# A change to a kernel

A Trainium2 kernel in raw Bass. Each change is traced through the code before it is run; then its result is given, and at the end why.

## The inputs

From the reference program:

~~~python
D_MODEL = 1024
BATCH = 1
SEQ = 256
DEPTH = 2
EPS = 1e-6
NEG_INF = -1e30
HEAD_DIM = 64
ATT_HEADS = 8
ATT_WIDTH = ATT_HEADS * HEAD_DIM
MOBA_BLOCK = 256
MOBA_TOPK = 3
MOBA_Q_CHUNK = 32
ROPE_THETA = 10000.0
CONV_WIDTH = 256
CONV_GROUPS = 4
CONV_KERNEL = 31
GLA_HEADS = 4
GLA_DK = 64
GLA_DV = 64
GLA_KWIDTH = GLA_HEADS * GLA_DK
GLA_VWIDTH = GLA_HEADS * GLA_DV
GLA_GATE_RANK = 16
GLA_TAU = 16.0
GLA_CHUNK = 64
MIX_WIDTH = ATT_WIDTH + CONV_WIDTH + GLA_VWIDTH
IN_WIDTH = 3 * ATT_WIDTH + 2 * CONV_WIDTH + 2 * GLA_KWIDTH + 2 * GLA_VWIDTH + GLA_GATE_RANK
D_FF = 2816
FFN_RES = 0.5
N_MOD = 9
DEPTH_2 = 4
N_MIXERS = 3
MEM_LEN = 256
DA_HEADS = 8
DA_QK_DIM = 64
DA_V_DIM = 2 * DA_QK_DIM
Q_BLOCK = 128
REL_BUCKETS = 32
REL_MAX_DIST = 128
HG_EXPAND = 128
HG_HEADS = D_MODEL // HG_EXPAND
HG_V_DIM = D_MODEL // HG_HEADS
HG_CHUNK = 64
SG_CHUNK = 128
SG_GROUPS = 8
SG_WIDTH = D_MODEL
SG_GROUP_DIM = SG_WIDTH // SG_GROUPS
CA_HEADS = 4
CA_HEAD_DIM = D_MODEL // CA_HEADS
def setup_inputs(seed=0):
    out = dict(first_inputs(seed))
    for name, value in second_inputs(seed + 1).items():
        if name != "x":
            out[name + "_2"] = value
    return out
def setup_inputs(seed=0):
    import zlib
    import numpy as np
    out = dict(_drawn_inputs(seed))
    spreads = {}
    factors = {'ffn1_norm': 2.807,
     'q_norm': 8.0,
     'k_norm': 8.0,
     'conv_b': 2.83,
     'conv_norm_g': 2.887,
     'conv_norm_b': 5.801,
     'gla_gate_b': 5.476,
     'gla_out_norm': 5.093,
     'ffn2_norm': 3.195,
     'norm_cross_2': 8.0,
     'norm_mem_2': 8.0,
     'norm_final_2': 2.819,
     'da_lk1_2': 3.573,
     'da_lk2_2': 6.297,
     'da_subln_2': 3.188,
     'hg_lower_bounds_2': 5.121,
     'hg_onorm_2': 6.033,
     'sg_vnorm_2': 8.0}
    for name, (base, spread) in spreads.items():
        noise = np.random.default_rng([zlib.crc32(name.encode()), seed]).standard_normal(out[name].shape)
        drawn = base * np.exp(spread * noise) if base else spread * noise
        out[name] = __import__('jax').numpy.asarray(drawn.astype(out[name].dtype))
    for name, factor in factors.items():
        out[name] = (out[name] * factor).astype(out[name].dtype)
    return out
~~~

## The kernel

This version passes the check below. Parts that the changes do not touch are left out, as marked.

~~~python
from contextlib import ExitStack
import numpy as np
import concourse.bass as bass
from concourse import mybir
F32 = mybir.dt.float32
F32R = mybir.dt.float32r
I32 = mybir.dt.int32
ALU = mybir.AluOpType
ACT = mybir.ActivationFunctionType
AX = mybir.AxisListType
P = 128
D = 1024
KT = D // P
S = 256
ST = S // P
DEPTH1 = 2
# ... lines 17 to 19 left out
HD = 64
EPS = 1e-6
NEG = -1e30
SLOTS = 4
UNIT = 2048
AHEAD = SLOTS - 1
N_MOD = 9
ADA_UNITS = N_MOD * D // 256
ADA_BUFS = 4
CONV_K = 31
TAU = 16.0
BUCKETS = 32
# ... lines 32 to 43 stand in the diff
        at, n = CONST[name]
        c[:a.shape[0], at:at + n] = a
# ... lines 46 to 49 left out
    rope = np.zeros((P, P))
# ... lines 51 to 81 left out
ROWS = {}
def _rows(tile, items):
    at = 0
    for name, n in items:
# ... lines 86 to 97 stand in the diff
                 pos=None, reads=None, modnorm=None, units=None, src=None, name=None, l=None, mixer=None,
                 uses=None, ada=None, last=None, gn=None, heads=None, masked=None, pairs=None, tree=None,
                 rope=None, j=None, layer=None, n=None, h=None, early=False, late=None, add=None, defer=None, turn=None, then=None):
        self.kind = kind
        self.i, self.gain, self.ready, self.bank = i, gain, ready, bank
        self.mod, self.source, self.free, self.pos = mod, source, free, pos
        self.reads, self.modnorm, self.units, self.src = reads, modnorm, units, src
        self.name, self.l, self.mixer, self.uses = name, l, mixer, uses
        self.ada, self.last, self.gn, self.heads = ada, last, gn, heads
        self.masked, self.pairs, self.tree, self.rope = masked, pairs, tree, rope
        self.j, self.layer, self.n, self.h, self.early, self.late = j, layer, n, h, early, late
        self.add, self.defer, self.turn, self.then = add, defer, turn, then
class Unit:
    def __init__(self, pos, slot, use, read, what, cols=256, token_major=False, bank=True):
        self.pos, self.slot, self.use, self.read, self.bank = pos, slot, use, read, bank
        self.what, self.cols, self.token_major = what, cols, token_major
class Plan:
    def __init__(self):
        self.stream = []
# ... lines 117 to 120 left out
    def unit(self, src, size, what, cols=256, token_major=False, bank=True):
# ... lines 122 to 135 left out
        st = Stage(kind="ffn", uses=list(self.uses), reads=list(self.reads), pos=len(self.stream))
        st.slots = [(s + i) % SLOTS for i in range(SLOTS)]
# ... lines 138 to 151 left out
def build(nc, a, out):
    ctx = ExitStack()
    with ctx:
        def sb(name, shape, dt=F32):
            return ctx.enter_context(nc.sbuf_tensor(name, shape, dt))
        def sem(name):
            return ctx.enter_context(nc.semaphore(name))
        raw = sb("raw", [P, SLOTS, UNIT])
# ... lines 160 to 167 left out
        glo = sb("glo", [P, 2, S], F32R)
        fhi = sb("fhi", [P, KT, S], F32R)
# ... lines 170 to 176 stand in the diff
        silu_c = sb("silu_c", [P, KT])
        taps = sb("taps", [P, DEPTH1, 2, CONV_K])
        rstd = sb("rstd", [P, 2, S])
        cs = sb("cs", [P, 2, S])
        gate_w = sb("gate_w", [P, DEPTH1, S])
        lower = sb("lower", [P, 2, KT])
        lam = sb("lam", [P, 16])
        stat = sb("stat", [P, 2, 16])
        W = sb("work", [P, 12860])
        ps = ctx.enter_context(nc.psum_tensor("ps", [P, 8, 512], F32))
        scratch = nc.dram_tensor("bias_rows", (P, 8, 384), F32, kind="Internal").ap()
        def const(name, rows=P):
            at, n = CONST[name]
            return con[0:rows, at:at + n]
        ident, ones, block = const("ident"), const("ones"), const("block")
        eps = const("eps")
        def col(name, i=0, n=1):
            tile, at = ROWS[name]
            return vec[:, VEC[tile] + at + i:VEC[tile] + at + i + n]
        def work(at, *dims):
            n = int(np.prod(dims))
            v = W[:, at:at + n]
            if len(dims) == 2:
                return v.rearrange("p (a b) -> p a b", a=dims[0])
            if len(dims) == 3:
                return v.rearrange("p (a b c) -> p a b c", a=dims[0], b=dims[1])
            return v
# ... lines 204 to 220 stand in the diff
        m_sq, m_rs = work(4608, 512), work(5120, 512)
        m_t, m_rope = work(5632, 2, 512), work(6656, 512)
# ... lines 223 to 241 left out
        hi_done = [sem(f"unit_hi{i}") for i in range(SLOTS)]
        lo_done = [sem(f"unit_lo{i}") for i in range(SLOTS)]
# ... lines 244 to 250 stand in the diff
            "ffn_hi ffn_lo ffn_scale x_new "
            "gn_sq gn_ss gn_ln gn_rs gn_out rope_mm rope_cos rope_done "
# ... lines 253 to 256 left out
        ada_landed = [sem(f"ada_landed{i}") for i in range(ADA_BUFS)]
        class Lane:
            def __init__(self, name, steps):
# ... lines 260 to 268 stand in the diff
        stages = plan.stages
        tally = dict.fromkeys("add defer norm modnorm ffn gn heads masked pairs tree rope project out diff".split(), 0)
# ... lines 271 to 274 left out
        def norm(name, i, ready, bank, mod=None, source=None):
            st = Stage(kind="norm", i=take("norm"), gain=(name, KT * i), ready=ready, bank=bank, mod=mod,
                       source=source, free=last_use[0], pos=len(plan.stream), reads=list(plan.reads),
                       modnorm=take("modnorm", mod is not None))
            stages.append(st)
            return st
        def project(name, units, src="h", l=0):
# ... lines 282 to 290 left out
        def ffn(w_in, w_out, mod=None, ada=None):
            st = plan.ffn(w_in, w_out)
            st.i, st.mod, st.ada = take("ffn"), mod, ada
            b = st.slots[1]
            last_use[0] = Unit(0, b, st.uses[b] + STEPS - 1, 0, None)
# ... lines 296 to 302 stand in the diff
            norm("ffn1_norm", l, ready, 2, mod=(l, 0))
            ready = ffn(a["ffn1_w_in"][l], a["ffn1_w_out"][l], mod=(l, 0), ada=((8, (4, 4) + 8 * (2,)), (52, 10 * (2,)))[l])
# ... lines 305 to 313 left out
            stages.append(Stage(kind="mix1", l=l, units=units, last=units[-1], gn=take("gn", 5), heads=take("heads", 8),
                                masked=take("masked", 8), pairs=take("pairs", 4), tree=take("tree"),
                                rope=take("rope", 4)))
# ... lines 317 to 319 left out
        for i in range(DEPTH2):
            wkv = a["ca_w_kv_2"][i]
            pos = len(plan.stream)
# ... lines 323 to 352 left out
            pos = len(plan.stream)
# ... lines 354 to 371 left out
        for st in stages:
# ... lines 373 to 376 left out
        for turn, st in enumerate(scaled_norms):
# ... lines 378 to 390 left out
        def split_ahead(split):
            at = [0]
            last = {}
            def ahead(pos, far=AHEAD):
                while at[0] < n_stream and at[0] <= pos + far:
                    s, use, _, size = plan.stream[at[0]]
                    if last.get(s, -1) >= max(pos, 0):
                        return
                    split(s, use, size)
                    last[s] = at[0]
                    at[0] += 1
            return ahead
        def tiles4(v, cols, keep=slice(None)):
            return v.rearrange("p (c t) -> p c t", t=cols)[:, keep, :]
        def ffn_pos(st, j):
            base = st.pos + 2 + 4 * (j - 1)
            return (st.pos, st.pos + 1, None, None) if j == 0 else (base, base + 1, base + 2, base + 3)
        def Lane_conv_s(l, k):
# ... lines 409 to 414 stand in the diff
            m = st.mixer
            if m.kind == "mix1":
# ... lines 417 to 428 left out
        def rows2(v):
            return v.rearrange("p (a b) -> p a b", a=2)
# ... lines 431 to 435 left out
        def _(sp):
            sent = [0]
            def load(semaphore, dst, src):
                sp.dma_start(dst, src).then_inc(semaphore, 16)
# ... lines 440 to 449 stand in the diff
                        sp.wait_ge(lo_done[s], use)
                    dst = raw[:, s, 0:size]
                    if size == D:
                        load(landed[s], dst, src)
                    else:
                        load(landed[s], dst.rearrange("p (k m) -> p k m", k=KT), src)
# ... lines 456 to 463 stand in the diff
                v = a[name]
                if len(v.shape) == 2:
                    v = v.rearrange("a b -> (a b)")
                return v.rearrange("(r c) -> r c", c=P)
# ... lines 468 to 485 stand in the diff
                    load(q["misc_in"], bias_rows[0:8, :], a["rel_bias_2"])
                    for n, name in enumerate(("da_lq1_2", "da_lk1_2", "da_lq2_2", "da_lk2_2")):
                        load(q["misc_in"], lam_in[:, n, :],
# ... lines 489 to 501 stand in the diff
                elif st.kind == "ffn":
                    stream(st.pos + 2)
                    if st.ada:
                        u, per = st.ada
                        stream(st.pos + 2 + 4)
                        if st.i:
                            sp.wait_ge(q["norm_lo"], 8 * (st.h + 1))
# ... lines 509 to 514 left out
                elif st.kind in ("project", "mix1", "out"):
                    if st.kind == "project" and st.name == "diff":
                        d = next(t for t in stages if t.kind == "diff" and t.units is st.units)
                        sp.wait_ge(q["ffn_lo"], STEPS * (3 + d.layer) + 1)
                        sp.wait_ge(q["bias_out"], 16)
# ... lines 520 to 527 left out
                elif st.kind == "final":
                    o = out.rearrange("o (t p) d -> p (o t) d", p=P)
                    for t in range(ST):
                        sp.wait_ge(q["final_c"], 4 * (t + 1))
                        load(q["out_done"], o[:, t:t + 1, :], tok[:, t:t + 1, :])
                    sp.wait_ge(q["out_done"], 16 * ST)
        @block_.gpsimd
        def _(pool):
            nc.gpsimd.memset(gate_w[96:128, :, :], 0.0).then_inc(q["pro_s"], 1)
            for s, use, _, size in plan.stream:
                if s in LO_ON_DVE:
                    continue
                pool.wait_ge(hi_done[s], use + 1)
                if use > 0:
                    pool.wait_ge(used[s], use)
                nc.gpsimd.tensor_tensor(wlo[:, s, 0:size], raw[:, s, 0:size], whi[:, s, 0:size].bitcast(F32),
                                        ALU.subtract).then_inc(lo_done[s], 1)
        @block_.scalar
        def _(act):
            f = nc.scalar.activation
            def round_hi(s, use, size):
                act.wait_ge(landed[s], 16 * (use + 1))
                if use > 0:
                    act.wait_ge(used[s], use)
# ... lines 552 to 577 stand in the diff
                i = st.i
                log_exp_tables()
                if 8 * i > 0:
                    act.wait_ge(q["norm_lo"], 8 * i)
                for p in range(4):
                    act.wait_ge(*st.ready[p])
                    if st.defer is not None:
# ... lines 585 to 593 stand in the diff
                f(rstd[:, 1, :], rstd[:, 0, :], ACT.Exp, scale=-0.5).then_inc(q["norm_rs"], 1)
                if st.source == "final" or st.defer is not None:
                    return
                if st.free and st.source is None:
                    act.wait_ge(used[st.free.slot], st.free.use + 1)
                hi = mhi if st.source == "mem" else hhi
                for k in range(KT):
                    act.wait_ge(q["norm_t"], 8 * st.turn + k + 1)
                    if st.mod is None:
                        f(hi[:, k, :], norm_x[:, k, :], ACT.Copy).then_inc(q["norm_hi"], 1)
                    else:
                        l, n = st.mod
                        at = 72 * l + 8 * (3 * n) + k
                        f(hi[:, k, :], norm_x[:, k, :], ACT.Identity, bias=mods[:, at:at + 1]).then_inc(q["norm_hi"], 1)
                if i:
                    ahead(st.pos)
            def ffn(st):
                A, B, _, O1 = st.slots
                for j in range(STEPS):
                    pa, pb, o0, o1 = ffn_pos(st, j)
                    ahead(pa)
                    if st.defer is not None:
                        act.wait_ge(read[A], st.reads[A] + j + 1)
                        f(silu_a, silu_a, ACT.Silu).then_inc(q["ffn_silu"], 1)
                    else:
# ... lines 619 to 621 left out
                        f(silu_a, ps[:, A, :], ACT.Silu).then_inc(read[A], 1)
# ... lines 623 to 626 left out
                    if st.defer is not None:
                        act.wait_ge(q["ffn_prod"], STEPS * st.defer + j + 1)
# ... lines 629 to 634 stand in the diff
                "c_k": (ACT.Copy, 1.0, lambda i: c_k), "c_q": (ACT.Copy, 0.125, lambda i: c_q),
# ... lines 636 to 835 left out
        def _(dve):
            v = nc.vector
            stt, tt, ts = v.scalar_tensor_tensor, v.tensor_tensor, v.tensor_scalar
            def take_lo(s, use, size):
                if s not in LO_ON_DVE:
                    return
                dve.wait_ge(hi_done[s], use + 1)
                if use > 0:
                    dve.wait_ge(used[s], use)
                tt(wlo[:, s, 0:size], raw[:, s, 0:size], whi[:, s, 0:size].bitcast(F32),
                   ALU.subtract).then_inc(lo_done[s], 1)
            ahead = split_ahead(take_lo)
# ... lines 848 to 858 stand in the diff
                v.memset(bias_cols[BUCKETS:BUCKETS + 1, :], NEG)
# ... lines 860 to 886 stand in the diff
                    m = ts(lam[:, j:j + 1], lam[:, j:j + 1], -LAM_INIT[j], None, ALU.add)
# ... lines 888 to 899 stand in the diff
                pro("sum_c", tt(lb[:, 12, :], lb[:, 12, :], lb[:, 11, :], ALU.add))
                pro("inv", v.reciprocal(lb[:, 13, :], lb[:, 12, :]))
# ... lines 902 to 907 left out
            def ada_pair(u, s=0):
                for c in range(2):
                    dve.wait_ge(ada_landed[(u + c) % ADA_BUFS], 16 * ((u + c) // ADA_BUFS + 1))
                if reduced[s]:
                    dve.wait_ge(q["ada_red"], reduced[s])
                reduced[s] = u + 2
                for k in range(KT):
                    for c in range(2):
                        w, acc = ada_raw[:, (u + c) % ADA_BUFS, k, :], ada_acc[:, 2 * s + c, :]
# ... lines 917 to 923 stand in the diff
                dve.wait_ge(q["ada_red"], u1)
# ... lines 925 to 940 stand in the diff
                    if p > 1:
# ... lines 942 to 950 left out
            def norm(st):
                i = st.i
                if st.defer is not None:
                    low_of_x(st, 3)
                    add_up(st)
                    ahead(st.pos)
                    return
                add_up(st)
                if st.early:
                    ahead(st.pos)
                name, at = st.gain
                if st.mod is not None:
                    l, n = st.mod
                    sc = 72 * l + 8 * (3 * n + 1)
                    dve.wait_ge(q["norm_t"], 8 * st.turn)
                    stt(gain[:, :], mods[:, sc:sc + 8], 1.0, col(name, at, KT), ALU.add, ALU.mult)\
                        .then_inc(q["norm_gain"], 1)
                    dve.wait_ge(q["norm_gain"], st.modnorm + 1)
                dve.wait_ge(q["norm_rs"], i + 1)
                hi, lo = (mhi, mlo) if st.source == "mem" else (hhi, hlo)
                def low(k):
                    shift = 0.0
                    if st.mod is not None:
                        c = 72 * l + 24 * n + k
                        shift = mods[:, c:c + 1]
# ... lines 976 to 984 stand in the diff
                    return
                low(KT - 1)
                if i:
                    ahead(st.pos)
            def ffn(st):
                lo0 = STEPS * st.i
                A, B, _, O1 = st.slots
                for j in range(STEPS):
                    pa, pb, o0, o1 = ffn_pos(st, j)
                    ahead(pb if st.defer is None else pa)
                    if st.defer is not None:
# ... lines 996 to 1002 left out
                        tt(silu_a, rows2(ps[:, A, :]), root, ALU.mult).then_inc(read[A], 1)
# ... lines 1004 to 1006 left out
                        tt(product, rows2(ps[:, B, :]), root, ALU.mult).then_inc(read[B], 1)
# ... lines 1008 to 1013 left out
                        tt(glo[:, :, :], product, ghi[:, :, :].bitcast(F32), ALU.subtract).then_inc(q["ffn_lo"], 1)
# ... lines 1015 to 1019 left out
                    tt(product, silu_a, rows2(ps[:, B, :]), ALU.mult).then_inc(read[B], 1)
                    ahead(o1 if j else pb + 1, AHEAD if j < STEPS - 1 else 2)
                    dve.wait_ge(q["ffn_hi"], lo0 + j + 1)
                    tt(glo[:, :, :], product, ghi[:, :, :].bitcast(F32), ALU.subtract).then_inc(q["ffn_lo"], 1)
                    if st.ada and j < STEPS - 1:
# ... lines 1025 to 1030 stand in the diff
                    ada_columns(u0, u0 + sum(per), st.i + 2, O1)
                if st.mod:
# ... lines 1033 to 1036 left out
                    ts(scale_out[:, :], mods[:, c:c + 8], 0.5, None, ALU.mult).then_inc(q["ffn_scale"], 1)
# ... lines 1038 to 1052 left out
            def outp(st):
                for n, u in enumerate(st.units):
                    ahead(u.pos)
                    bank = out_bank(st, n)
# ... lines 1057 to 1132 left out
                m.then_inc(q["level_cp"], 1)
            def mix1(st):
# ... lines 1135 to 1140 stand in the diff
                            return
                        j, t = divmod(tap[0], 2)
# ... lines 1143 to 1151 left out
                def rope(b):
                    t = m_t[:, b % 2, :]
                    sin, cos = (cs[:, n:n + 1, :].broadcast_to([P, 2, S]) for n in (1, 0))
                    g = 2 * (st.rope + b)
                    dve.wait_ge(q["rope_mm"], st.rope + b + 1)
                    if st.rope + b > 0:
                        dve.wait_ge(q["rope_done"], st.rope + b)
                    tt(rows2(m_rope), rows2(ps[:, 6 + b % 2, :]), sin, ALU.mult).then_inc(q["rope_cos"], 1)
                    tt(rows2(t), rows2(t), cos, ALU.mult).then_inc(q["rope_cos"], 1)
# ... lines 1161 to 1193 left out
                causal = const("causal")
                gate_ready = 4 * l + 4
                def source(h, L):
# ... lines 1197 to 1292 left out
            def tree8(st):
                dve.wait_ge(q["mix_f"], MIX_F[0] + 16 + 4)
                def source(h, L):
# ... lines 1296 to 1371 left out
        def _(pe):
            mm = nc.tensor.matmul
            def turn(dst, src):
                n = src.shape[0]
                return nc.tensor.transpose(dst, src, ident[0:n, 0:n])
# ... lines 1377 to 1398 left out
            def unit(u, src, h, extra=()):
# ... lines 1400 to 1411 left out
                for m in range(u.cols // P if not u.token_major else ST):
                    for k in range(KT):
# ... lines 1414 to 1417 left out
                        if u.token_major:
# ... lines 1419 to 1421 left out
                            o = mm(dst, xl[:, k, c], th[:, k, :], start=False, stop=last)
                        else:
# ... lines 1424 to 1441 stand in the diff
                            k = 2 * p + kk
                            o = turn(ps[:, 4 + p, at:at + P], tok[:, t, P * k:P * k + P])
# ... lines 1444 to 1455 stand in the diff
                    turn(ps[:, 1, 32 * n:32 * n + CONV_K], conv_rows[0:CONV_K, n // 2, P * (n % 2):P * (n % 2) + P])
                turn(ps[0:BUCKETS, 1, 128:136], bias_rows[0:8, :]).then_inc(q["misc_turned"], 1)
                pe.wait_ge(*PRO.at(0, "cols"))
# ... lines 1459 to 1468 stand in the diff
                if st.bank < SLOTS:
                    if st.reads[st.bank] > 0:
                        pe.wait_ge(read[st.bank], st.reads[st.bank])
                if st.add is not None:
                    pe.wait_ge(q["norm_add"], 3 * st.add + 3)
                    for k in range(2):
                        o = mm(ps[:, st.bank, 0:S], ones, norm_x[:, k, :], start=k == 0, stop=k == 1)
                for p in range(4 if st.add is None else 0):
                    pe.wait_ge(q["norm_sq"], 4 * st.i + p + 1)
                    for k in (2 * p, 2 * p + 1):
                        o = mm(ps[:, st.bank, 0:S], ones, norm_x[:, k, :], start=k == 0, stop=k == KT - 1)
                o.then_inc(q["norm_ss"], 1)
# ... lines 1481 to 1549 left out
            def group_sum(g, bank, src, what):
                pe.wait_ge(q["gn_sq"], g + 1)
                mm(ps[:, bank, :], what, src, start=True, stop=True).then_inc(q["gn_ss"], 1)
            def level(st, L, Q, K, heads, dst, part):
# ... lines 1554 to 1566 left out
            def over_tokens(dst, V, cols, A):
                mm(dst[:, 0:S], V[:, 0, cols], A[:, 0:S], start=True, stop=False)
# ... lines 1569 to 1574 stand in the diff
                    if n == 2:
                        pe.wait_ge(*bank_read(us[1]))
# ... lines 1577 to 1589 left out
                pe.wait_ge(q["rope_done"], st.rope + 4)
# ... lines 1591 to 1634 left out
            def rope(st, b):
# ... lines 1636 to 1736 left out
            def outp(st):
                for n, u in enumerate(st.units):
# ... lines 1739 to 1742 left out
                    bank = out_bank(st, n)
# ... lines 1744 to 1778 left out
~~~

## The check

Each version is built for the chip and then run in the instruction-level simulator with its race detector on. The run must end, and the outputs must be finite and agree with the reference within bounds. A version can fail by a data race, a semaphore race, a deadlock, NaN or inf, wrong values, a read of memory that it has not written, or a refusal by the build. The simulator fills memory that was never written with NaN and refuses most reads of bytes that still belong to an earlier tile.

## Change 1, to the kernel above

~~~diff
--- before.py
+++ after.py
@@ -32,12 +32,13 @@
 LO_ON_DVE = (0, 1, 2, 3)
 CONST = {}
 _at = 0
-for _name, _n in (("ident", 128), ("ones", 128), ("block", 128), ("rope", 128), ("causal", 384),
-                  ("level", 7 * 128), ("tril", 128), ("freq", 1), ("eps", 1), ("one", 1), ("bucket", 384)):
+for _name, _n in (("ident", 128), ("ones", 128), ("freq", 1), ("eps", 1), ("one", 1), ("block", 128), ("rope", 128),
+                  ("causal", 384), ("level", 7 * 128), ("tril", 128), ("bucket", 384)):
     CONST[_name] = (_at, _n)
     _at += _n
 N_CONST = _at
 N_RESIDENT = CONST["bucket"][0]
+N_FIRST = CONST["block"][0]
 def shape_constants():
     c = np.zeros((P, N_CONST), np.float32)
     def put(name, a):
@@ -86,12 +87,11 @@
         ROWS[name] = (tile, at)
         at += n
     assert at <= P
-_rows(0, (("ffn1_norm", 16), ("mix_norm", 16), ("ffn2_norm", 16), ("c", 8), ("norm_mem_2", 8),
-          ("norm_final_2", 8), ("hg_lower_bounds_2", 32), ("sg_vnorm_2", 8), ("conv_b", 4),
+_rows(0, (("c", 8), ("ffn1_norm", 16), ("ada_b0", 72)))
+_rows(1, (("mix_norm", 16), ("ffn2_norm", 16), ("norm_mem_2", 8), ("norm_final_2", 8), ("hg_lower_bounds_2", 32), ("sg_vnorm_2", 8), ("conv_b", 4),
           ("conv_norm_g", 4), ("conv_norm_b", 4), ("gla_gate_b", 4)))
-_rows(1, (("norm_mix_2", 32), ("norm_cross_2", 32), ("norm_ffn_2", 32), ("da_subln_2", 2),
+_rows(2, (("norm_mix_2", 32), ("norm_cross_2", 32), ("norm_ffn_2", 32), ("da_subln_2", 2),
           ("hg_onorm_2", 1), ("q_norm", 2), ("k_norm", 2), ("gla_out_norm", 2)))
-_rows(2, (("ada_b0", 72),))
 _rows(3, (("ada_b1", 72),))
 class Stage:
     def __init__(self, kind, i=None, gain=None, ready=None, bank=None, mod=None, source=None, free=None,
@@ -170,7 +170,8 @@
         flo = sb("flo", [P, KT, S], F32R)
         con = sb("con", [P, N_RESIDENT])
         vec = sb("vec", [P, 380])
-        VEC = (0, 128, 236, 308)
+        VEC_COLS = (96, 104, 105, 72)
+        VEC = (0, 96, 200, 305)
         mods = sb("mods", [P, 2 * N_MOD * KT])
         gain = sb("gain", [P, KT])
         scale_out = sb("scale_out", [P, KT])
@@ -204,17 +205,17 @@
         norm_x = work(0, KT, S)
         silu_a, product = work(2048, 2, S), work(2560, 2, S)
         tok = work(2048, ST, D)
+        tok_mem, tok_x = (raw[:, n, :].rearrange("p (t d) -> p t d", t=ST) for n in range(2))
+        mem = raw[:, 2, :].rearrange("p (k s) -> p k s", k=KT)
         ada_acc, ada_raw = work(3584, 4, 256), work(4608, ADA_BUFS, KT, 256)
         rows = raw[:, 3, 0:512].rearrange("p (t c) -> p t c", t=4)
         conv_rows = raw[:, 3, 512:1024].rearrange("p (l c) -> p l c", l=DEPTH1)
         bucket = raw[:, 3, 1024:1408]
-        pos_i = raw[:, 3, 1408:1664].bitcast(I32)
-        bias_rows, bias_cols = raw[:, 3, 1664:1696], raw[:, 3, 1696:1704]
-        bias_vec = raw[:, 3, 1664:2048]
-        angle, turns, turned_sin, turned_cos = (raw[:, 2, 256 * n:256 * (n + 1)] for n in range(4))
-        bias_line = raw[:, 2, 1024:1408]
-        lb = raw[:, 2, 1408:1536].rearrange("p (n c) -> p n c", n=16)
-        lam_in = raw[:, 2, 1536:2048].rearrange("p (n c) -> p n c", n=4)
+        bias_line = raw[:, 3, 1408:1792]
+        bias_rows, bias_cols = raw[:, 3, 1792:1824], raw[:, 3, 1824:1832]
+        lam_in, lb = work(3072, 4, P), work(3072, 16, KT)
+        angle, turns = work(3072, S), work(3328, S)
+        pos_i, turned_sin, turned_cos = cs[:, 0, :].bitcast(I32), cs[:, 1, :], cs[:, 0, :]
         mq, mk, mv = work(0, 4, S), work(1024, 4, S), work(2048, ST, 512)
         m_s, m_pt = work(3072, 2, 384), work(3840, 2, 384)
         conv_h, conv_acc = work(11776, 2, S + CONV_K - 1), work(12348, 2, S)
@@ -244,7 +245,7 @@
         used = [sem(f"unit_used{i}") for i in range(SLOTS)]
         read = [sem(f"bank_read{i}") for i in range(SLOTS)]
         q = {n: sem(n) for n in (
-            "const_in mem_in token_in rows_in misc_in bias_out aux_in "
+            "const_in const_rest mem_in token_in rows_first rows_in misc_in bias_out aux_in "
             "rows_turned misc_turned bias_mm vec_copied tok_turned tok_copied pro_v pro_s c_ready "
             "ada_sum ada_red ada_col "
             "ffn_out ffn_silu ffn_prod norm_sq norm_add norm_ss norm_ln norm_rs norm_gain norm_t norm_hi norm_lo "
@@ -260,9 +261,10 @@
                 self.sem, self.steps = q[name], steps.split()
             def at(self, i, name):
                 return self.sem, i * len(self.steps) + self.steps.index(name) + 1
-        PRO = Lane("pro_v", "vec cols line pos ang sin_a sin_b sin_c sin_d sin_e sin_f sin cos_a cos_b cos_c "
-                   "cos_d cos_e cos_f cos_g cos lam_m lam_s lam_d lam cols_s mx_a mx_b mx_c mx_d sum_a sum_b sum_c "
+        PRO = Lane("pro_v", "vec vec_rest cols line cols_s lam_m lam_s pos ang sin_a sin_b sin_c sin_d sin_e sin_f sin cos_a cos_b "
+                   "cos_c cos_d cos_e cos_f cos_g cos lam_d lam mx_a mx_b mx_c mx_d sum_a sum_b sum_c "
                    "inv e0 e1 lb_a lb lb_rest")
+        FIRST_ROWS = ("c", "ffn1_norm", "ada_b0")
         LEVELS = 9
         LAM_INIT = [0.8 - 0.6 * float(np.exp(-0.3 * 3 * j)) for j in range(2)]
         plan = Plan()
@@ -296,7 +298,7 @@
             stages.append(st)
             return [(q["x_new"], 4 * st.i + p + 1) for p in range(4)]
         stages.append(Stage(kind="prologue"))
-        norm("norm_mem_2", 0, [(q["tok_copied"], p + 1) for p in range(4)], 4, source="mem")
+        norm("norm_mem_2", 0, [(q["tok_copied"], p + 1) for p in range(4)], 2, source="mem")
         stages.append(Stage(kind="start"))
         ready = [(q["tok_copied"], p + 5) for p in range(4)]
         for l in range(DEPTH1):
@@ -409,6 +411,9 @@
             return q["conv_s"], 4 * l + k
         def tree_base(n):
             return n
+        ADA_BY_PE = (4, 8)
+        def summed(u):
+            return 8 * (u if isinstance(u, int) and u <= ADA_BY_PE[0] else u - ADA_BY_PE[1] + ADA_BY_PE[0])
         SG_V = SG_T = 4
         MIX_F = (0, 20)
         def mixer_tile(st, k):
@@ -440,10 +445,9 @@
             def stream(upto):
                 while sent[0] < min(upto, n_stream):
                     s, use, src, size = plan.stream[sent[0]]
-                    if use == 0 and s >= 2:
-                        sp.wait_ge(*PRO.at(0, "lb_rest"))
-                        sp.wait_ge(q["bias_out"], 16)
-                        sp.wait_ge(q["c_ready"], 5)
+                    if use == 0:
+                        sp.wait_ge(*((q["tok_turned"], 4), (q["tok_turned"], 8), (q["norm_t"], 8),
+                                     (q["bias_out"], 16))[s])
                     if use > 0:
                         sp.wait_ge(hi_done[s], use)
                     if use > 0:
@@ -456,8 +460,10 @@
                     sent[0] += 1
             def ada(u):
                 l, w = divmod(u, ADA_UNITS)
-                if u >= ADA_BUFS:
-                    sp.wait_ge(q["ada_sum"], 8 * (2 * ((u - ADA_BUFS) // 2) + 2))
+                if ADA_BUFS + ADA_BY_PE[0] <= u < ADA_BUFS + ADA_BY_PE[1]:
+                    sp.wait_ge(q["ada_red"], u - ADA_BUFS + 1)
+                elif u >= ADA_BUFS:
+                    sp.wait_ge(q["ada_sum"], summed(2 * ((u - ADA_BUFS) // 2) + 2))
                 view = a["ada_w"][l].rearrange("(k p) m -> p k m", p=P)
                 load(ada_landed[u % ADA_BUFS], ada_raw[:, u % ADA_BUFS], view[:, :, 256 * w:256 * (w + 1)])
             def flat(name):
@@ -468,18 +474,26 @@
             for st in stages:
                 if st.kind == "prologue":
                     c = a["constants"]
-                    load(q["const_in"], con[:, :], c[:, 0:N_RESIDENT])
-                    load(q["mem_in"], tok, a["mem_2"].rearrange("o (t p) d -> p (o t) d", p=P))
-                    for name, (tile, at) in ROWS.items():
+                    load(q["const_in"], con[:, 0:N_FIRST], c[:, 0:N_FIRST])
+                    def row(semaphore, name):
+                        tile, at = ROWS[name]
                         if name in ("q_norm", "k_norm", "gla_out_norm"):
                             for half in (0, HD):
-                                load(q["rows_in"], rows[at:at + DEPTH1, tile, half:half + HD], a[name])
+                                load(semaphore, rows[at:at + DEPTH1, tile, half:half + HD], a[name])
                         elif name.startswith("ada_b"):
-                            load(q["rows_in"], rows[at:at + 72, tile, :],
+                            load(semaphore, rows[at:at + 72, tile, :],
                                  a["ada_b"][int(name[-1])].rearrange("(r c) -> r c", c=P))
                         else:
                             src = flat(name)
-                            load(q["rows_in"], rows[at:at + src.shape[0], tile, :], src)
+                            load(semaphore, rows[at:at + src.shape[0], tile, :], src)
+                    for name in FIRST_ROWS:
+                        row(q["rows_first"], name)
+                    load(q["mem_in"], tok_mem, a["mem_2"].rearrange("o (t p) d -> p (o t) d", p=P))
+                    for u in range(2):
+                        ada(u)
+                    for name in ROWS:
+                        if name not in FIRST_ROWS:
+                            row(q["rows_in"], name)
                     load(q["misc_in"], conv_rows[0:CONV_K], a["conv_w"].rearrange("l k c -> k l c"))
                     load(q["misc_in"], bucket[0:BUCKETS + 1, :], c[0:BUCKETS + 1, N_RESIDENT:N_CONST])
                     load(q["misc_in"], pos_i, a["positions"].partition_broadcast(P).rearrange("p a s -> p (a s)"))
@@ -489,13 +503,16 @@
                              a[name].partition_broadcast(P).rearrange("p a b -> p (a b)"))
                     sp.wait_ge(q["pro_s"], 1)
                     load(q["misc_in"], gate_w[112:128, :, :], a["gla_gate_w"].rearrange("l r c -> r l c"))
-                    for u in range(ADA_BUFS):
+                    for u in range(2, ADA_BUFS):
                         ada(u)
-                    sp.wait_ge(q["tok_turned"], 4)
-                    load(q["token_in"], tok, a["x"].rearrange("o (t p) d -> p (o t) d", p=P))
-                    for u in range(ADA_BUFS, 8):
+                    load(q["token_in"], tok_x, a["x"].rearrange("o (t p) d -> p (o t) d", p=P))
+                    for u in range(4, 6):
+                        ada(u)
+                    stream(1)
+                    for u in range(6, 8):
                         ada(u)
                     stream(2)
+                    load(q["const_rest"], con[:, N_FIRST:], c[:, N_FIRST:N_RESIDENT])
                     sp.wait_ge(*PRO.at(0, "line"))
                     load(q["bias_out"], scratch.rearrange("r h c -> h r c"),
                          bias_line[0:8, :].rearrange("h (o c) -> h o c", o=1).broadcast_to([8, P, 384]))
@@ -552,26 +569,20 @@
                 f(whi[:, s, 0:size], raw[:, s, 0:size], ACT.Copy).then_inc(hi_done[s], 1)
             ahead = split_ahead(round_hi)
             def prologue(st):
+                act.wait_ge(*PRO.at(0, "vec"))
+                f(silu_c[:, :], col("c", 0, KT), ACT.Silu).then_inc(q["c_ready"], 1)
                 for p in range(4):
                     act.wait_ge(q["tok_turned"], p + 1)
-                    f(x[:, 2 * p:2 * p + 2, :], ps[:, 4 + p, :], ACT.Copy).then_inc(q["tok_copied"], 1)
-                act.wait_ge(*PRO.at(0, "vec"))
-                f(silu_c[:, :], col("c", 0, KT), ACT.Silu).then_inc(q["c_ready"], 1)
+                    f(mem[:, 2 * p:2 * p + 2, :], ps[:, 4 + p, :], ACT.Copy).then_inc(q["tok_copied"], 1)
+            def rope_tables():
                 act.wait_ge(*PRO.at(0, "sin"))
                 f(cs[:, 1, :], turned_sin, ACT.Sin).then_inc(q["c_ready"], 1)
                 act.wait_ge(*PRO.at(0, "cos"))
                 f(cs[:, 0, :], turned_cos, ACT.Sin).then_inc(q["c_ready"], 1)
-                act.wait_ge(*PRO.at(0, "lam_s"))
-                f(lam[:, 8:12], lam[:, 4:8], ACT.Exp).then_inc(q["c_ready"], 1)
-                act.wait_ge(*PRO.at(0, "mx_d"))
-                f(lb[:, 8:12, :], lb[:, 4:8, :], ACT.Exp).then_inc(q["c_ready"], 1)
             def start(st):
                 for p in range(4):
                     act.wait_ge(q["tok_turned"], 4 + p + 1)
-                    act.wait_ge(q["norm_t"], 8)
-                    act.wait_ge(q["norm_sq"], 4)
                     f(x[:, 2 * p:2 * p + 2, :], ps[:, 4 + p, :], ACT.Copy).then_inc(q["tok_copied"], 1)
-                ahead(-1)
             def log_exp_tables():
                 nc.scalar.preload_act_table_set("natural_log_exp_and_others")
             def norm(st):
@@ -585,9 +596,12 @@
                         name, at = st.gain
                         for k in (2 * p, 2 * p + 1):
                             f(fhi[:, k, :], x[:, k, :], ACT.Copy, scale=col(name, at + k)).then_inc(q["norm_hi"], 1)
-                    f(norm_x[:, 2 * p:2 * p + 2, :], x[:, 2 * p:2 * p + 2, :], ACT.Square).then_inc(q["norm_sq"], 1)
+                    src = mem if st.source == "mem" else x
+                    f(norm_x[:, 2 * p:2 * p + 2, :], src[:, 2 * p:2 * p + 2, :], ACT.Square).then_inc(q["norm_sq"], 1)
                 if st.early or st.defer is not None:
                     ahead(st.pos)
+                if i == 1:
+                    ahead(-1, 1)
                 act.wait_ge(q["norm_ss"], i + 1)
                 f(rstd[:, 0, :], ps[:, st.bank, 0:S], ACT.Ln, bias=eps, scale=1.0 / D).then_inc(q["norm_ln"], 1)
                 act.wait_ge(q["norm_ln"], i + 1)
@@ -629,6 +643,13 @@
                     if st.uses[O1] + j > 0:
                         act.wait_ge(used[O1], st.uses[O1] + j)
                     f(ghi[:, :, :], product, ACT.Copy).then_inc(q["ffn_hi"], 1)
+                    if (st.i, j) == (0, 8):
+                        rope_tables()
+                    if (st.i, j) == (3, 1):
+                        f(lam[:, 8:12], lam[:, 4:8], ACT.Exp).then_inc(q["c_ready"], 1)
+                    if (st.i, j) == (3, 5):
+                        act.wait_ge(*PRO.at(0, "mx_d"))
+                        f(lb[:, 8:12, :], lb[:, 4:8, :], ACT.Exp).then_inc(q["c_ready"], 1)
                 ahead(ffn_pos(st, STEPS)[3] - 2, 2)
             COPIES = {
                 "c_r": (ACT.Silu, 1.0, lambda i: c_r), "c_g": (ACT.Copy, 1.0, lambda i: c_g),
@@ -848,11 +869,16 @@
             def pro(name, ins):
                 ins.then_inc(q["pro_v"], 1)
                 dve.wait_ge(*PRO.at(0, name))
-            def prologue(st):
+            def first_columns(st):
                 dve.wait_ge(q["rows_turned"], 1)
-                for t, n in enumerate((128, 105, 72, 72)):
-                    m = v.tensor_copy(vec[:, VEC[t]:VEC[t] + n], ps[:, 0, 128 * t:128 * t + n])
-                pro("vec", m)
+                pro("vec", v.tensor_copy(vec[:, 0:VEC_COLS[0]], ps[:, 0, 0:VEC_COLS[0]]))
+                dve.wait_ge(q["c_ready"], 1)
+                ada_pair(0, 0)
+            def other_columns(st):
+                dve.wait_ge(q["rows_turned"], 2)
+                for t in range(1, 4):
+                    m = v.tensor_copy(vec[:, VEC[t]:VEC[t] + VEC_COLS[t]], ps[:, 0, 128 * t:128 * t + VEC_COLS[t]])
+                pro("vec_rest", m)
                 dve.wait_ge(q["misc_turned"], 1)
                 for n in range(4):
                     v.tensor_copy(taps[:, n // 2, n % 2, :], ps[:, 1, 32 * n:32 * n + CONV_K])
@@ -860,27 +886,34 @@
                 pro("cols", v.tensor_copy(bias_cols[0:BUCKETS, :], ps[0:BUCKETS, 1, 128:136]))
                 dve.wait_ge(q["misc_turned"], 2)
                 pro("line", v.tensor_copy(bias_line[0:8, :], ps[0:8, 0, 0:384]))
-                pro("pos", v.tensor_copy(angle, pos_i))
-                pro("ang", ts(angle, angle, const("freq"), None, ALU.mult))
+                pro("cols_s", ts(lam[:, 14:16], col("q_norm", 0, 2), 0.125, None, ALU.mult))
+                tt(lam_in[:, 0, :], lam_in[:, 0, :], lam_in[:, 1, :], ALU.mult)
+                pro("lam_m", tt(lam_in[:, 2, :], lam_in[:, 2, :], lam_in[:, 3, :], ALU.mult))
+                v.tensor_reduce(lam[:, 4:6], rows2(lam_in[:, 0, :]), AX.X, ALU.add)
+                pro("lam_s", v.tensor_reduce(lam[:, 6:8], rows2(lam_in[:, 2, :]), AX.X, ALU.add))
+            def prologue(st):
+                first_columns(st)
+                other_columns(st)
+                ada_pair(2, 1)
+            def turned_angle(name, dst, shift):
                 turn = 2 * np.pi
                 t1 = 6.28125
                 t2 = float(np.float32(np.round((turn - t1) * 2 ** 22) / 2 ** 22))
                 t3 = float(turn - t1 - t2)
                 magic = 1.5 * 2 ** 23
-                for name, dst, shift in (("sin", turned_sin, 0.0), ("cos", turned_cos, 0.25)):
-                    pro(name + "_a", ts(turns, angle, 1.0 / turn, shift, ALU.mult, ALU.add))
-                    pro(name + "_b", ts(turns, turns, magic, None, ALU.add))
-                    pro(name + "_c", ts(turns, turns, magic, None, ALU.subtract))
-                    pro(name + "_d", stt(dst, turns, -t1, angle, ALU.mult, ALU.add))
-                    pro(name + "_e", stt(dst, turns, -t2, dst, ALU.mult, ALU.add))
-                    pro(name + "_f", stt(dst, turns, -t3, dst, ALU.mult, ALU.add))
-                    if shift:
-                        pro(name + "_g", ts(dst, dst, turn / 4, None, ALU.add))
-                    pro(name, ts(dst, dst, 3.1415925, -3.1415925, ALU.min, ALU.max))
-                tt(lam_in[:, 0, :], lam_in[:, 0, :], lam_in[:, 1, :], ALU.mult)
-                pro("lam_m", tt(lam_in[:, 2, :], lam_in[:, 2, :], lam_in[:, 3, :], ALU.mult))
-                v.tensor_reduce(lam[:, 4:6], rows2(lam_in[:, 0, :]), AX.X, ALU.add)
-                pro("lam_s", v.tensor_reduce(lam[:, 6:8], rows2(lam_in[:, 2, :]), AX.X, ALU.add))
+                if not shift:
+                    pro("pos", v.tensor_copy(angle, pos_i))
+                    pro("ang", ts(angle, angle, const("freq"), None, ALU.mult))
+                pro(name + "_a", ts(turns, angle, 1.0 / turn, shift, ALU.mult, ALU.add))
+                pro(name + "_b", ts(turns, turns, magic, None, ALU.add))
+                pro(name + "_c", ts(turns, turns, magic, None, ALU.subtract))
+                pro(name + "_d", stt(dst, turns, -t1, angle, ALU.mult, ALU.add))
+                pro(name + "_e", stt(dst, turns, -t2, dst, ALU.mult, ALU.add))
+                pro(name + "_f", stt(dst, turns, -t3, dst, ALU.mult, ALU.add))
+                if shift:
+                    pro(name + "_g", ts(dst, dst, turn / 4, None, ALU.add))
+                pro(name, ts(dst, dst, 3.1415925, -3.1415925, ALU.min, ALU.max))
+            def lambdas():
                 dve.wait_ge(q["c_ready"], 4)
                 pro("lam_d", tt(lam[:, 0:2], lam[:, 10:12], lam[:, 8:10], ALU.subtract))
                 for j in range(2):
@@ -888,12 +921,13 @@
                 pro("lam", m)
                 for j in range(2):
                     ts(lam[:, 12 + j:13 + j], col("da_subln_2", j), 1.0 - LAM_INIT[j], None, ALU.mult)
-                pro("cols_s", ts(lam[:, 14:16], col("q_norm", 0, 2), 0.125, None, ALU.mult))
+            def bounds_spread():
                 bounds = col("hg_lower_bounds_2", 0, 32).rearrange("p (n k) -> p n k", n=4)
                 pro("mx_a", tt(lb[:, 0, :], bounds[:, 0, :], bounds[:, 1, :], ALU.max))
                 pro("mx_b", tt(lb[:, 0, :], lb[:, 0, :], bounds[:, 2, :], ALU.max))
                 pro("mx_c", tt(lb[:, 0, :], lb[:, 0, :], bounds[:, 3, :], ALU.max))
                 pro("mx_d", tt(lb[:, 4:8, :], bounds, lb[:, 0:1, :].broadcast_to([P, 4, KT]), ALU.subtract))
+            def lower_bounds():
                 dve.wait_ge(q["c_ready"], 5)
                 pro("sum_a", tt(lb[:, 12, :], lb[:, 8, :], lb[:, 9, :], ALU.add))
                 pro("sum_b", tt(lb[:, 12, :], lb[:, 12, :], lb[:, 10, :], ALU.add))
@@ -917,7 +951,7 @@
                         if k == 0:
                             m = ts(acc, w, silu_c[:, 0:1], None, ALU.mult)
                         else:
-                            dve.wait_ge(q["ada_sum"], 8 * u + 2 * k + c - 1)
+                            dve.wait_ge(q["ada_sum"], summed(u) + 2 * k + c - 1)
                             m = stt(acc, w, silu_c[:, k:k + 1], acc, ALU.mult, ALU.add)
                         m.then_inc(q["ada_sum"], 1)
             def ada_columns(u0, u1, batch, bank):
@@ -925,16 +959,12 @@
                 for l in range(DEPTH1):
                     a0, a1 = max(2 * u0, 72 * l), min(2 * u1, 72 * (l + 1))
                     if a0 < a1:
-                        m = tt(mods[:, a0:a1], ps[:, bank, a0:a1], vec[:, VEC[2 + l] + a0 - 72 * l:VEC[2 + l] + a1 - 72 * l], ALU.add)
+                        m = tt(mods[:, a0:a1], ps[:, bank, a0:a1], col(f"ada_b{l}", a0 - 72 * l, a1 - a0), ALU.add)
                 m.then_inc(q["ada_col"], 1)
                 dve.wait_ge(q["ada_col"], batch)
             def start(st):
-                dve.wait_ge(q["c_ready"], 1)
-                dve.wait_ge(q["tok_turned"], 8)
-                for u in range(0, 8, 2):
-                    ada_pair(u, u // 2 % 2)
+                ahead(-1, 1)
                 ada_columns(0, 8, 1, 3)
-                ahead(-1)
             def add_up(st):
                 for p in range(1, 4 if st.add is not None else 1):
                     dve.wait_ge(q["norm_sq"], 4 * st.i + p + 1)
@@ -976,9 +1006,10 @@
                     dve.wait_ge(q["norm_hi"], 8 * i + k + 1)
                     stt(lo[:, k, :], norm_x[:, k, :], shift, hi[:, k, :].bitcast(F32), ALU.add, ALU.subtract)\
                         .then_inc(q["norm_lo"], 1)
+                src = mem if st.source == "mem" else x
                 for k in range(KT):
                     g = gain[:, k:k + 1] if st.mod is not None else col(name, at + k)
-                    stt(norm_x[:, k, :], x[:, k, :], g, rstd[:, 1, :], ALU.mult, ALU.mult).then_inc(q["norm_t"], 1)
+                    stt(norm_x[:, k, :], src[:, k, :], g, rstd[:, 1, :], ALU.mult, ALU.mult).then_inc(q["norm_t"], 1)
                     if k and st.source != "final":
                         low(k - 1)
                 if st.source == "final":
@@ -1025,6 +1056,16 @@
                         u0, per = st.ada
                         for n in range(per[j] // 2):
                             ada_pair(u0 + sum(per[:j]) + 2 * n, n)
+                    if (st.i, j) == (0, 4):
+                        turned_angle("sin", turned_sin, 0.0)
+                    if (st.i, j) == (0, 6):
+                        turned_angle("cos", turned_cos, 0.25)
+                    if (st.i, j) == (3, 2):
+                        lambdas()
+                    if (st.i, j) == (3, 4):
+                        bounds_spread()
+                    if (st.i, j) == (3, 6):
+                        lower_bounds()
                 ahead(ffn_pos(st, STEPS)[3] - 2, 1)
                 if st.ada:
                     u0, per = st.ada
@@ -1135,6 +1176,8 @@
                 us, l = st.units, st.l
                 tap = [0]
                 base = 2 * CONV_K * l
+                dve.wait_ge(q["const_rest"], 16)
+                dve.wait_ge(q["c_ready"], 3)
                 def taps_on(n):
                     for _ in range(n):
                         if tap[0] >= 2 * CONV_K:
@@ -1424,18 +1467,25 @@
                             o = product(dst, (th[:, k, c], tl[:, k, c]), xh[:, k, :], xl[:, k, :], k == 0, k == KT - 1)
                 o.then_inc(used[u.slot], 1)
             def ada_pair(u, s, bank):
-                pe.wait_ge(q["ada_sum"], 8 * (u + 2))
+                pe.wait_ge(q["ada_sum"], summed(u + 2))
                 for c in range(2):
                     for t in range(2):
                         at = 2 * (u + c) + t
                         dst = ps[:, bank, at:at + 1] if isinstance(u, int) else ps[:, bank, bass.ds(at, 1)]
                         o = mm(dst, ada_acc[:, 2 * s + c, P * t:P * t + P], ones[:, 0:1], start=True, stop=True)
                 o.then_inc(q["ada_red"], 2)
-            def turn_tokens(n):
+            def ada_direct(u, bank):
+                pe.wait_ge(ada_landed[u % ADA_BUFS], 16 * (u // ADA_BUFS + 1))
+                for t in range(2):
+                    dst = ps[:, bank, 2 * u + t:2 * u + t + 1]
+                    for k in range(KT):
+                        o = mm(dst, ada_raw[:, u % ADA_BUFS, k, P * t:P * t + P], silu_c[:, k:k + 1], start=k == 0,
+                               stop=k == KT - 1)
+                o.then_inc(q["ada_red"], 1)
+            def turn_tokens(n, tok):
                 for p in range(4):
                     if n:
                         pe.wait_ge(q["tok_copied"], p + 1)
-                        pe.wait_ge(q["norm_ln"], 1)
                     for kk in range(2):
                         for t in range(ST):
                             at = 256 * kk + P * t
@@ -1444,12 +1494,15 @@
                     o.then_inc(q["tok_turned"], 1)
             def prologue(st):
                 pe.wait_ge(q["const_in"], 16)
+                pe.wait_ge(q["rows_first"], 16 * len(FIRST_ROWS))
+                turn(ps[:, 0, 0:VEC_COLS[0]], rows[0:VEC_COLS[0], 0, :]).then_inc(q["rows_turned"], 1)
                 pe.wait_ge(q["mem_in"], 16)
-                turn_tokens(0)
-                n_rows = sum(2 if r in ("q_norm", "k_norm", "gla_out_norm") else 1 for r in ROWS)
+                turn_tokens(0, tok_mem)
+                n_rows = sum(2 if r in ("q_norm", "k_norm", "gla_out_norm") else 1 for r in ROWS) - len(FIRST_ROWS)
                 pe.wait_ge(q["rows_in"], 16 * n_rows)
-                for t, n in enumerate((128, 105, 72, 72)):
-                    o = turn(ps[:, 0, 128 * t:128 * t + n], rows[0:n, t, :])
+                pe.wait_ge(*PRO.at(0, "vec"))
+                for t in range(1, 4):
+                    o = turn(ps[:, 0, 128 * t:128 * t + VEC_COLS[t]], rows[0:VEC_COLS[t], t, :])
                 o.then_inc(q["rows_turned"], 1)
                 pe.wait_ge(q["misc_in"], 16 * 9)
                 for n in range(4):
@@ -1459,10 +1512,12 @@
                 mm(ps[0:8, 0, 0:384], bias_cols[0:BUCKETS + 1, :], bucket[0:BUCKETS + 1, :], start=True,
                    stop=True).then_inc(q["misc_turned"], 1)
             def start(st):
+                ada_pair(0, 0, 3)
                 pe.wait_ge(q["token_in"], 16)
-                turn_tokens(1)
-                for u in range(0, 8, 2):
-                    ada_pair(u, u // 2 % 2, 3)
+                turn_tokens(1, tok_x)
+                ada_pair(2, 1, 3)
+                for u in range(*ADA_BY_PE):
+                    ada_direct(u, 3)
             def norm(st, late=False):
                 if (st.early or st.defer is not None) and not late:
                     return
@@ -1569,6 +1624,7 @@
                 return mm(dst[:, P:S], V[:, 1, cols], A[:, S:S + P], start=False, stop=True)
             def mix1(st):
                 us, l = st.units, st.l
+                pe.wait_ge(q["const_rest"], 16)
                 for n, u in enumerate(us):
                     extra = [(q["gn_out"], st.gn + n - 9)] if n >= 10 else []
                     unit(u, "h", st.h, extra)
~~~

### Trace

1. Hunks in order.
- `CONST` is reordered, adding `N_FIRST`.
- `_rows` are regrouped into tiles of 96, 104, 105 and 72 rows.
- `VEC` and `VEC_COLS` change.
- Staging views move: `tok_mem`, `tok_x`, `mem` to raw slots 0, 1, 2; `bias_line` to slot 3; `lam_in`, `lb`, `angle`, `turns` to work 3072; `pos_i`, `turned_sin`, `turned_cos` to `cs`.
- Semaphores `const_rest` and `rows_first` are added, and the `PRO` order changes.
- The memory norm goes to bank 2.
- `summed` and `ADA_BY_PE` are new, as are the first-use stream waits and the `ada` waits.
- SP prologue order changes.
- ACT prologue, `start` and norm source change, with hooks in ffn 0 and 3.
- DVE prologue is split, with matching hooks.
- mix1 gains waits.
- PE gains `ada_direct` and a reordered prologue and start.

2. Constants and columns. `N_FIRST` = 128+128+1+1+1 = 259, and bucket is still last, so `N_RESIDENT` keeps its value. Tile 0 is 8+16+72 = 96. Tile 1 is 16+16+8+8+32+8+4+4+4+4 = 104. Tile 2 is 96+2+1+2+2+2 = 105. Tile 3 is 72. `VEC` = (0, 96, 200, 305) ends at 377 of 380. In PSUM bank 0 the last column is 384+72 = 456, below 512.

3. Who reads the late constants? Block, rope, causal, level and tril arrive under `const_rest`. DVE and PE both open mix1 with `wait_ge(q["const_rest"], 16)`. Earlier readers use `ident`, `ones`, `eps` and `freq`, all in the first part. ACT's constants inside mix1 are not printed.

4. Overlap in raw. Slot 3 holds rows 0..512, conv_rows to 1024, bucket to 1408, bias_line to 1792, bias_rows to 1824 and bias_cols to 1832: disjoint. `bias_vec` loses its definition; no printed line uses it. `tok_mem` and `tok_x` are 2×1024 and `mem` is 8×256, each exactly one slot.

5. When are those slots overwritten?
- Slot 0 waits `tok_turned` 4, the last PE read of `tok_mem`.
- Slot 1 waits `tok_turned` 8.
- Slot 2 waits `norm_t` 8: the eighth DVE read of `mem`; ACT's squares precede it through `norm_ss` and `norm_rs`.
- Slot 3 waits `bias_out` 16, after `line`, itself after `misc_turned` 2 and all the turns.

6. Work region. `lam_in` is 3072..3584 and `ada_acc` starts at 3584. `angle` and `turns` overwrite `lam_in` in ffn 0, after `pro("lam_s")` has been waited for. ffn uses 2048..3072. `lb` lives there in ffn 3, after the mixers' `m_s`. SP's diff project waits `ffn_lo` at 34 and may load into work during ffn 3; its destination is left out, so nothing printed makes an overlap.

7. `cs` reuse. `pos_i` in `cs[:, 0]` is copied to `angle` at j=4, and `turned_cos` writes the same bytes at j=6, on the same engine after the `pos` wait. ACT takes both sines at j=8, waiting `sin` and `cos`. mix1 on DVE waits `c_ready` 3. The DMA of `pos_i` reaches DVE through `misc_in` on PE and `misc_turned`.

8. `PRO` counts. Calls run vec, vec_rest, cols, line, cols_s, lam_m, lam_s, pos, ang, sin steps, cos steps, lam_d, lam, mx_a..mx_d, sum_a onward: the lane's order. Does ACT's Exp at (3,1) lack a `lam_s` wait? It already waited for `cos`, a larger count on that semaphore. DVE (3,2) waits `c_ready` 4 from ACT (3,1); ACT (3,5) waits mx_d from DVE (3,4); DVE (3,6) waits 5. Each producer is at an earlier j, so no cycle forms. If the deferred DVE branch skipped the hooks, ffn 3 would lose them, but the deferred form scales `x` by a column gain with no mods. ffn 3 is the second ffn of layer 1, and its `mod` argument is not printed. `lam[:, 12+j]` has no increment of its own, but later DVE increments follow it in the FIFO.

9. Ada counts.
- DVE pair 0 makes `ada_sum` 16, pair 2 makes it 32.
- SP's `ada(4)` and `ada(5)` wait `summed(2)` = 16; `ada(6)` and `ada(7)` wait `summed(4)` = 32.
- PE pairs give `ada_red` 2 and 4; four `ada_direct` calls give 8.
- `ada(8)`..`ada(11)` wait `ada_red` 5..8, each the release of its buffer.
- `ada(12)` waits `summed(10)` = 8·6 = 48, which pair 8 reaches (32+16).
- Inside pair 8 the base is `summed(8)` = 32. `reduced` gives 2 for s=0 and 4 for s=1, the last PE reads of those accumulators.
- `ada_landed[0]` reads 16, 32, 48 for units 0, 4, 8, each DMA issued after the previous was observed.

10. `ada_direct` arithmetic. The stationary operand is the 128×128 slice of `ada_raw`, the moving one `silu_c[:, k:k+1]`, both fp32 in SBUF; eight k steps give Σ w·silu into column 2u+t, what the DVE path plus ones gives. Each column's `start=k == 0` clears written bits over bank 3. The Trainium skill's PSUM page says bits are cleared, not data, and every earlier column's group is already complete. `silu_c` reaches PE through `c_ready` 1, DVE and `ada_sum`.

11. Prologue banks. PE writes bank 0 columns 0..96, then waits `PRO vec` before the other rows go to bank 0. DVE reads bank 0 for `vec_rest` while PE fills bank 1; the bias product waits `cols`, past `vec_rest`. The memory norm sums in bank 2. Could norm 1's sum in bank 2 race with ACT's Ln? Norm 1's squares follow ACT's `norm_ln` 1 wait, and PE waits for them. Banks 4..7 are rewritten only after `tok_copied` p+1. DVE reads bank 3 only after `ada_red` 8.

12. Removed waits. ACT `start` drops `norm_t` 8 and `norm_sq` 4. They guarded `x`, which the memory norm no longer reads since `src` is `mem` in both places. Norm 1's squares over `norm_x` still wait `norm_lo` 8.

13. Deadlock walk.
- SP issues rows_first, mem, ada 0 and 1, rows, misc (the gate load after the Pool memset), ada 2 and 3, and token without cyclic waits.
- `ada(4)` needs DVE pair 0: vec, silu and landed units, all issued.
- `ada(6)` needs DVE pair 2, after `misc_turned` 2, whose loads are issued.
- `stream(2)` needs PE's second token turn, which needs `token_in` and ACT's mem copies.
- DVE `start` runs `ahead(-1, 1)`, position 0 only, waiting `hi_done[0]`. ACT makes it in norm 1 after `tok_copied` 8 and `norm_lo` 8, both independent of DVE `start`. `landed[0]` comes from `stream(1)`.
- PE's `ada_direct(6)` needs SP `ada(6)`, free of DVE `start`.
No cycle closes.

14. DMA counts. `rows_first` is 3×16; `rows_in` subtracts those three; `misc_in` is conv, bucket, positions, bias, four lambdas and gate = 9.

15. Weighing. No printed line yields a fault. The riskiest new access is the weight DMA into raw slot 2 over `mem`, closed by `(q["norm_t"], 8)`; next is work 3072 in ffn 3 beside unprinted diff loads. The forecast is that the version passes.

Verdict before the run: it passes the check (chance of passing: 83 in 100).

### Result

The version passed the check. It also gave the right result on a Trainium2 chip.

## Why change 1 passed

A near version failed with a data race:

~~~text
PsumBankConflict: PSUM bank conflict (core 0): PE WRITE(ps) and the earlier DVE READ(ps) both use PSUM bank 0, partitions 0-31, and nothing orders them: the earlier instruction is DVE instruction #1 and engine PE is only synchronized with DVE instructions through #0.
Prior Instruction I-5282 : DVE TensorCopy wait:S[rows_turned]>=1 out=[dt.float32@vec_set:[[380, 128], [1, 96]]] in=[dt.float32@ps_set:[[4096, 128], [1, 96]]]  update:S[pro_v]++1
[cut]
~~~

From that version to this one:

~~~diff
--- before.py
+++ after.py
@@ -648,5 +648,5 @@
                     if (st.i, j) == (3, 1):
                         f(lam[:, 8:12], lam[:, 4:8], ACT.Exp).then_inc(q["c_ready"], 1)
-                    if (st.i, j) == (3, 3):
+                    if (st.i, j) == (3, 5):
                         act.wait_ge(*PRO.at(0, "mx_d"))
                         f(lb[:, 8:12, :], lb[:, 4:8, :], ACT.Exp).then_inc(q["c_ready"], 1)
@@ -905,13 +905,13 @@
                     pro("pos", v.tensor_copy(angle, pos_i))
                     pro("ang", ts(angle, angle, const("freq"), None, ALU.mult))
-                    pro(name + "_a", ts(turns, angle, 1.0 / turn, shift, ALU.mult, ALU.add))
-                    pro(name + "_b", ts(turns, turns, magic, None, ALU.add))
-                    pro(name + "_c", ts(turns, turns, magic, None, ALU.subtract))
-                    pro(name + "_d", stt(dst, turns, -t1, angle, ALU.mult, ALU.add))
-                    pro(name + "_e", stt(dst, turns, -t2, dst, ALU.mult, ALU.add))
-                    pro(name + "_f", stt(dst, turns, -t3, dst, ALU.mult, ALU.add))
-                    if shift:
-                        pro(name + "_g", ts(dst, dst, turn / 4, None, ALU.add))
-                    pro(name, ts(dst, dst, 3.1415925, -3.1415925, ALU.min, ALU.max))
+                pro(name + "_a", ts(turns, angle, 1.0 / turn, shift, ALU.mult, ALU.add))
+                pro(name + "_b", ts(turns, turns, magic, None, ALU.add))
+                pro(name + "_c", ts(turns, turns, magic, None, ALU.subtract))
+                pro(name + "_d", stt(dst, turns, -t1, angle, ALU.mult, ALU.add))
+                pro(name + "_e", stt(dst, turns, -t2, dst, ALU.mult, ALU.add))
+                pro(name + "_f", stt(dst, turns, -t3, dst, ALU.mult, ALU.add))
+                if shift:
+                    pro(name + "_g", ts(dst, dst, turn / 4, None, ALU.add))
+                pro(name, ts(dst, dst, 3.1415925, -3.1415925, ALU.min, ALU.max))
             def lambdas():
                 dve.wait_ge(q["c_ready"], 4)
@@ -922,5 +922,5 @@
                 for j in range(2):
                     ts(lam[:, 12 + j:13 + j], col("da_subln_2", j), 1.0 - LAM_INIT[j], None, ALU.mult)
-            def lower_bounds():
+            def bounds_spread():
                 bounds = col("hg_lower_bounds_2", 0, 32).rearrange("p (n k) -> p n k", n=4)
                 pro("mx_a", tt(lb[:, 0, :], bounds[:, 0, :], bounds[:, 1, :], ALU.max))
@@ -928,4 +928,5 @@
                 pro("mx_c", tt(lb[:, 0, :], lb[:, 0, :], bounds[:, 3, :], ALU.max))
                 pro("mx_d", tt(lb[:, 4:8, :], bounds, lb[:, 0:1, :].broadcast_to([P, 4, KT]), ALU.subtract))
+            def lower_bounds():
                 dve.wait_ge(q["c_ready"], 5)
                 pro("sum_a", tt(lb[:, 12, :], lb[:, 8, :], lb[:, 9, :], ALU.add))
@@ -1063,4 +1064,6 @@
                         lambdas()
                     if (st.i, j) == (3, 4):
+                        bounds_spread()
+                    if (st.i, j) == (3, 6):
                         lower_bounds()
                 ahead(ffn_pos(st, STEPS)[3] - 2, 1)
@@ -1498,4 +1501,5 @@
                 n_rows = sum(2 if r in ("q_norm", "k_norm", "gla_out_norm") else 1 for r in ROWS) - len(FIRST_ROWS)
                 pe.wait_ge(q["rows_in"], 16 * n_rows)
+                pe.wait_ge(*PRO.at(0, "vec"))
                 for t in range(1, 4):
                     o = turn(ps[:, 0, 128 * t:128 * t + VEC_COLS[t]], rows[0:VEC_COLS[t], t, :])
~~~

The tightest place is PSUM bank 0 in the split prologue. PE turns tile 0 into columns 0 to 96 and DVE copies them out with the `vec` step. PE then writes tiles 1 to 3 into the same bank, at other columns. The skill's PSUM page says that different engines on one bank and quadrant collide even at disjoint columns. The line that keeps them apart is `pe.wait_ge(*PRO.at(0, "vec"))`, placed before `for t in range(1, 4):`.

The near version lacks that line. Its message names bank 0, partitions 0-31, a PE write, and DVE instruction #1, a TensorCopy of `[1, 96]` that waits `rows_turned` and increments `pro_v`. That is the `vec` copy. PE's only knowledge of DVE went through #0, so `mem_in`, `rows_in` and the token turns, which go to banks 4 to 7, did not order the copy. The part of the message shown does not print the PE instruction; it is likely the turn of tile 1.

The other edits between the two versions split `lower_bounds`, move ACT's Exp to `(3, 5)` and take the angle steps out of `if not shift`. The last gives the cosine its own steps, so `cos` in `PRO` can be reached. The near run stopped at the conflict, so what these would have done is not run.

The trace in hindsight. The forecast was right. Step 11 decided it: PE writes bank 0 columns 0 to 96, "then waits `PRO vec` before the other rows go to bank 0", exactly the order whose absence the near run reports. Step 8 counted the `PRO` order and the (3,1) to (3,6) handshakes correctly.

Step 12 holds too: the memory norm reads `mem` and not `x`, and norm 1's squares still wait `norm_lo` 8. 

Steps 3, 6 and 8 rested on left-out lines: ACT's constants in mix1, the destination of the diff loads beside work 3072, and the deferred branch of ffn 3. The pass settles those doubts in the simulator, and the right result on the chip agrees. The riskiest access named, slot 2 over `mem`, is closed by `(q["norm_t"], 8)`.

To carry over. When one batch of PE writes to a PSUM bank is split so that another engine reads the first part early, check that PE waits for that read before it writes any other column of the same bank and quadrant.
